# A change to a kernel

A Trainium2 kernel in raw Bass. Each change is traced through the code before it is run; then its result is given, and at the end why.

## The inputs

From the reference program:

~~~python
D_MODEL = 1024
BATCH = 1
SEQ = 256
DEPTH = 2
CTX_LEN = 256
GRID_W = 64
HEAD_DIM = 64
N_HEADS = 8
N_KV_HEADS = 2
GQA = N_HEADS // N_KV_HEADS
ATTN_WIDTH = N_HEADS * HEAD_DIM
KV_WIDTH = N_KV_HEADS * HEAD_DIM
WINDOW = 128
ATTN_BLOCK = 128
ATTN_SCALE = HEAD_DIM ** -0.5
ROPE_BASE = 10000.0
CONV_WIDTH = D_MODEL // 4
GM_WIDTH = D_MODEL // 4
GM_GROUPS = 4
GM_HEAD = GM_WIDTH // GM_GROUPS
CHUNK = 128
MIX_WIDTH = ATTN_WIDTH + CONV_WIDTH + GM_WIDTH
IN_WIDTH = ATTN_WIDTH + 2 * KV_WIDTH + 3 * CONV_WIDTH + 2 * GM_WIDTH
SPLIT_POINTS = (ATTN_WIDTH,
                ATTN_WIDTH + KV_WIDTH,
                ATTN_WIDTH + 2 * KV_WIDTH,
                ATTN_WIDTH + 2 * KV_WIDTH + CONV_WIDTH,
                ATTN_WIDTH + 2 * KV_WIDTH + 2 * CONV_WIDTH,
                ATTN_WIDTH + 2 * KV_WIDTH + 3 * CONV_WIDTH,
                ATTN_WIDTH + 2 * KV_WIDTH + 3 * CONV_WIDTH + GM_WIDTH)
N_GROUPS = 4
EXP_PER_GROUP = 8
TOP_K = 2
MOE_BLOCK = 128
def setup_inputs(seed=0):
    out = dict(first_inputs(seed))
    for name, value in second_inputs(seed + 1).items():
        if name != "x":
            out[name + "_2"] = value
    return out
def setup_inputs(seed=0):
    import zlib
    import numpy as np
    out = dict(_drawn_inputs(seed))
    spreads = {}
    factors = {'attn_sink': 8.0,
     'gm_bs': 5.396,
     'b_rg': 6.98,
     'b_re': 3.906,
     'swa_sinks_2': 8.0,
     'ssm_norm_w_2': 3.565,
     'norm_xq_w_2': 8.0,
     'norm_mem_w_2': 8.0}
    for name, (base, spread) in spreads.items():
        noise = np.random.default_rng([zlib.crc32(name.encode()), seed]).standard_normal(out[name].shape)
        drawn = base * np.exp(spread * noise) if base else spread * noise
        out[name] = __import__('jax').numpy.asarray(drawn.astype(out[name].dtype))
    for name, factor in factors.items():
        out[name] = (out[name] * factor).astype(out[name].dtype)
    return out
~~~

## The kernel

This version passes the check below. Parts that the changes do not touch are left out, as marked.

~~~python
from collections import defaultdict
from contextlib import ExitStack
import numpy as np
import concourse.bass as bass
from concourse import mybir
F32 = mybir.dt.float32
I32 = mybir.dt.int32
ALU = mybir.AluOpType
ACT = mybir.ActivationFunctionType
AX = mybir.AxisListType.X
P = 128
D = 1024
DC = D // P
DEPTH = 2
NX = 2
NH, HD, NKV = 8, 64, 2
GQA = NH // NKV
E = 32
NG, EPG = 4, 8
ALPHA = (2 * DEPTH) ** 0.25
EPS = 1e-6
QSCALE = HD ** -0.5
MEM_QSCALE = 256 ** -0.5
RING = 4
TILE = DC * 512
UNROLL = 4
OVERFLOW = tuple((2 * n - 1) // (P + 1) for n in (4 * P, 2 * P))
ADA_TILES, IN_TILES, OUT_TILES = 12, 4, 2
IN2_TILES, OUT2_TILES, MEM_TILES = 12, 4, 8
_C = {}
# ... lines 31 to 37 left out
CONST_W = _o
# ... lines 39 to 43 left out
    def put(name, v):
        v = np.asarray(v, np.float32)
        c[:, _C[name]:_C[name] + v.shape[1]] = v
# ... lines 47 to 60 left out
        row = (pos // 64).astype(np.float32)[:, None] * fr
# ... lines 62 to 72 left out
def build(nc, d):
    with ExitStack() as ctx:
        program(nc, d, ctx)
def program(nc, d, ctx):
    def sb(name, shape, dt=F32):
        return ctx.enter_context(nc.sbuf_tensor(name, shape, dt))
    def sem(name):
        return ctx.enter_context(nc.semaphore(name))
    cst = sb("cst", [P, CONST_W])
    ring = sb("ring", [P, RING, DC, 512])
    S = sb("S", [P, 4, D])
    hb = sb("hb", [P, 4, D])
    hT = sb("hT", [P, 4 * D])
    modB = sb("modB", [P, 4, D])
    lnB = sb("lnB", [P, 2, D])
    small = sb("small", [P, 1024])
    cact = sb("cact", [P, DC, 2])
    slot_tok = sb("slot_tok", [P, E + OVERFLOW[0]], I32)
    dest = sb("dest", [P, 4, 2], I32)
    gates = sb("gates", [P, 2, 4])
    ovid = sb("ovid", [P, 9], I32)
    idcol = sb("idcol", [P, 2], I32)
    SCR = 15000
    scr = sb("scr", [P, SCR])
    ps = ctx.enter_context(nc.psum_tensor("ps", [P, 8, 512], F32))
    def const(name, w=P, off=0):
        return cst[:, _C[name] + off:_C[name] + off + w]
    ident = const("ident")
    iota = const("iota")
    class Carve:
        def __init__(self, start=0):
            self.at = start
        def __call__(self, *shape):
            n = int(np.prod(shape))
            v = scr[:, self.at:self.at + n]
            self.at += n
            assert self.at <= SCR, self.at
            if len(shape) == 2:
                v = v.rearrange("p (a b) -> p a b", a=shape[0])
            if len(shape) == 3:
                v = v.rearrange("p (a b c) -> p a b c", a=shape[0], b=shape[1])
            return v
    hT8 = hT[:, :].rearrange("p (c t) -> p c t", c=DC)
    hT16 = hT[:, :].rearrange("p (c t) -> p c t", c=16)
    cv = Carve()
    sbuf_s = cv(2, 512)
    sbuf_p = cv(2, 512)
    sbuf_pT = cv(2, 4, 128)
    attn_end = cv.at
    cv = Carve()
    mrow = cv(6144)
    badr = cv(6144)
    cv = Carve(attn_end)
    ropet = cv(512)
    vA = cv(4, 128)
# ... lines 128 to 131 left out
    ccT = cv(512)
    uT = cv(2, 2, 258)
    gmw = cv(4, 128)
    cv = Carve()
    xg = cv(2, D)
    xgT = cv(2, DC, 128)
    eb = cv(2, 512)
    gbuf = cv(2, 512)
    gT = cv(2, 4, 128)
# ... lines 141 to 143 left out
    cv = Carve()
# ... lines 145 to 151 left out
    sc0 = cv(32)
    sc1 = cv(32)
    ovx = cv(32)
    bo = [cv(4, 41), cv(4, 41)]
    R = [cv(4, 128), cv(4, 128)]
    ov3 = cv(8, 32)
    ov4 = cv(8, 32)
    idxf = cv(41)
    cv = Carve()
    yg = [cv(2, D), cv(2, D)]
    cv = Carve(attn_end)
# ... lines 163 to 173 left out
    cv = Carve(attn_end)
# ... lines 175 to 181 left out
    W = sbuf_s
# ... lines 183 to 191 left out
        def __init__(self):
            self.at = 0
        def __call__(self, n):
            v = small[:, self.at:self.at + n]
            self.at += n
            assert self.at <= 1024
            return v
# ... lines 199 to 222 left out
    cbB = col(12)
    ce = col(16).rearrange("p (c x) -> p c x", c=8)
    ov1 = col(8)
    mod_d = nc.dram_tensor("mod_scratch", (2, 6 * D), F32, kind="Internal").ap()
    tok_d = nc.dram_tensor("tok_scratch", (512, D), F32, kind="Internal").ap()
    ys_d = nc.dram_tensor("ys_scratch", ((E + OVERFLOW[0]) * P, D), F32, kind="Internal").ap()
    ring_full = [sem(f"ring_full{i}") for i in range(RING)]
# ... lines 230 to 235 left out
    bada_in = sem("bada_in")
    rows_out = sem("rows_out")
    mod_in = sem("mod_in")
    rows_ready = sem("rows_ready")
    mod_used = sem("mod_used")
    c_exp, c_ready = sem("c_exp"), sem("c_ready")
# ... lines 242 to 250 left out
    idx_ready = sem("idx_ready")
    tok_ready = sem("tok_ready")
    comb_in = [sem("comb_in0"), sem("comb_in1")]
# ... lines 254 to 258 left out
    m_h1, m_h3 = sem("m_h1"), sem("m_h3")
    m_e = sem("m_e")
    m_g = sem("m_g")
    m_gt, m_ge = sem("m_gt"), sem("m_ge")
    m_y, m_ye = sem("m_y"), sem("m_ye")
# ... lines 264 to 269 left out
    def acc(n):
        return ps[:, n % 4, :]
    def tpb(n):
        return ps[:, 4 + n % 2, :]
    def scb(n):
        return ps[:, 6 + n % 2, :]
    SEG_A = ADA_TILES + IN_TILES + OUT_TILES
    SEG_B = IN2_TILES + OUT2_TILES + MEM_TILES
# ... lines 278 to 295 left out
    def par_a(l, k):
        return 16 * (10 * l + k)
    def par_b(l, k):
        return 16 * (20 + 12 * l + k)
    block = ctx.enter_context(nc.Block())
    @block.tensor
    def _(pe):
        T = defaultdict(int)
        mm = nc.tensor.matmul
        def acc_bank():
            if T["acc"] >= 4:
                pe.wait_ge(acc_free, T["acc"] - 3)
            T["acc"] += 1
            return acc(T["acc"] - 1)
        def tp_bank():
            if T["tp"] >= 2:
                pe.wait_ge(tp_free, T["tp"] - 1)
            T["tp"] += 1
            return tpb(T["tp"] - 1)
        def sc_bank():
            if T["sc"] >= 2:
                pe.wait_ge(sc_free, T["sc"] - 1)
            T["sc"] += 1
            return scb(T["sc"] - 1)
        def tile(g):
            pe.wait_ge(ring_full[g % RING], 16 * (g // RING + 1))
            return ring[:, g % RING, :, :]
        def release(g):
            released[g] = (acc_free, T["acc"])
        def need(name, s, n=1):
            T[name] += n
            pe.wait_ge(s, T[name])
        def turn(chunks):
            bank = tp_bank()
            for i, c in enumerate(chunks):
                last = nc.tensor.transpose(bank[:, i * P:(i + 1) * P], c, ident)
            last.then_inc(tp_full, 1)
        def turn_rows(t, src, n):
            for c in range(0, n, 4):
                turn([src[:, (c + i) * P:(c + i + 1) * P] for i in range(min(4, n - c))])
        def rows_times(lhs, w, cols, n=DC):
            bank = acc_bank()
            for c in range(n):
                last = mm(bank[:, 0:cols], lhs(c), w(c), start=(c == 0), stop=(c == n - 1))
            last.then_inc(acc_full, 1)
# ... lines 341 to 359 left out
        def gqa_score(qT, kT, lo, hi):
            def score(n, h):
                bank = sc_bank()
                o = HD * (h % 2)
                mm(bank[:, 0:hi(n) - lo(n)], qT[o:o + HD, h // 2, n * P:(n + 1) * P],
                   kT[o:o + HD, h // GQA, lo(n):hi(n)], start=True, stop=True).then_inc(sc_full, 1)
            return score
        pe.wait_ge(const_in, 16 * 3)
        for l in range(DEPTH):
            g = baseA[l]
            nt = 4 if l < DEPTH - 1 else NX
            if l == 0:
                pe.wait_ge(c_ready, 1)
            for j in range(ADA_TILES):
                w = tile(g)
                bank = acc_bank()
                for c in range(DC):
                    last = mm(bank[0:2, :], cact[:, c, :], w[:, c, :], start=(c == 0), stop=(c == DC - 1))
                last.then_inc(acc_full, 1)
                release(g)
                g += 1
# ... lines 381 to 468 left out
            def turn_tokens(u, landed):
                pe.wait_ge(m_xg[u], landed)
                for j in range(2):
                    for i in range(4):
                        c = 4 * j + i
                        last = nc.tensor.transpose(ps[:, 4 + j, i * P:(i + 1) * P],
                                                   xg[:, u, c * P:(c + 1) * P], ident)
                    last.then_inc(m_xt, 1)
            turn_tokens(0, 16 * (gpar_before[l][0] + 1))
            with pe.Fori(0, E // UNROLL) as i:
                for u in range(UNROLL):
                    p = u % 2
                    def moe_tile(k):
                        q = G0 + 3 * u + k
                        pe.wait_ge(ring_full[q % RING], i * 48 + 16 * (q // RING + 1))
                        return ring[:, q % RING, :, :]
                    b = i * UNROLL + (B0 + u)
                    pe.wait_ge(m_xe, i * (2 * UNROLL) + 2 * (X0 + u + 1))
                    w = moe_tile(0)
                    for c in range(DC):
                        last = mm(ps[:, p, :], xgT[:, p, c, :], w[:, c, :], start=(c == 0), stop=(c == DC - 1))
                    last.then_inc(m_h1, 1)
                    w = moe_tile(1)
                    for c in range(DC):
                        last = mm(ps[:, 2 + p, :], xgT[:, p, c, :], w[:, c, :], start=(c == 0), stop=(c == DC - 1))
                    last.then_inc(m_h3, 1)
                    turn_tokens(1 - p, i * 32 + 16 * (gpar_before[l][1 - p] + (u + 1) // 2 + 1))
                    pe.wait_ge(m_g, b + 1)
                    for c in range(4):
                        last = nc.tensor.transpose(ps[:, p, c * P:(c + 1) * P], gbuf[:, p, c * P:(c + 1) * P], ident)
                    last.then_inc(m_gt, 1)
                    w = moe_tile(2).rearrange("p (k n) x -> p k (n x)", n=2)
                    pe.wait_ge(m_ge, b + 1)
                    for n in range(2):
                        for c in range(4):
                            last = mm(ps[:, 6 + n, :], gT[:, p, c, :], w[:, c, n * 512:(n + 1) * 512],
                                      start=(c == 0), stop=(c == 3))
                    last.then_inc(m_y, 1)
            pe.wait_ge(m_xe, 2 * (X0 + E + 1))
            pe.wait_ge(m_ye, B0 + E)
            o = ov[l]
            slots = [(G0 + 3 * E + k) % RING for k in range(3)]
            pe.wait_ge(idx_ready, l + 1)
            n_over = pe.value_load(ovid[0:1, 8:9], min_val=0, max_val=8)
            with pe.If(n_over > 0):
# ... lines 514 to 540 left out
        for l in range(DEPTH):
# ... lines 542 to 546 left out
            pe.wait_ge(tp_free, T["tp"])
            def rows(cols, off=0):
                nonlocal g
                w = tile(g)
                for t in range(NX):
                    rows_times(lambda c: hT16[:, off + c, t * P:(t + 1) * P], lambda c: w[:, c, 0:cols], cols)
                release(g)
                g += 1
            def cols_T(off=0):
                nonlocal g
                w = tile(g)
                for m in range(0, 4, 2):
                    bank = acc_bank()
                    for q in range(2):
                        for c in range(DC):
                            last = mm(bank[:, q * 256:(q + 1) * 256], w[:, c, (m + q) * P:(m + q + 1) * P],
                                      hT16[:, off + c, :], start=(c == 0), stop=(c == DC - 1))
                    last.then_inc(acc_full, 1)
                release(g)
                g += 1
# ... lines 567 to 592 left out
            mm(bank[:, 72:80], const("ones"), spf[:, 0, 0:8], start=True, stop=False)
            mm(bank[:, 72:80], const("uincl"), spf[:, 1, 0:8], start=False, stop=True).then_inc(acc_full, 1)
            def fox_score(n, h):
                bank = sc_bank()
                o = HD * (h % 2)
                mm(bank[:, 0:256], qbT[o:o + HD, h // 2, n * P:(n + 1) * P], kbT[o:o + HD, h // 2, :],
                   start=True, stop=False)
                mm(bank[:, 0:256], spf[:, 0, h:h + 1].to_broadcast([P, P]), const("uincl", 256),
                   start=False, stop=False)
                mm(bank[:, 0:256], spf[:, 1, h:h + 1].to_broadcast([P, P]), const("z0", 256),
                   start=False, stop=True).then_inc(sc_full, 1)
            attention([(n, h) for n in range(NX) for h in range(NH)], fox_score,
                      lambda n, h, k: vbB[:, k, h * HD:(h + 1) * HD], 2, HD)
# ... lines 606 to 621 left out
            def decay(i):
                t, q4 = i // 4, i % 4
                bank = sc_bank()
                for q in range(4):
                    h = 4 * q4 + q
                    last = mm(bank[:, q * P:(q + 1) * P], dta[:, t, h:h + 1].to_broadcast([P, P]),
                              const("uincl"), start=True, stop=True)
                last.then_inc(sc_full, 1)
            decay(0)
            decay(1)
            for i in range(8):
# ... lines 633 to 643 left out
                if q4 % 2 == 1:
                    last.then_inc(acc_full, 1)
                    if t == 1:
                        bank = acc_bank()
                        need("v", v_ready) if q4 == 1 else None
                        mm(bank, xc[:, 10 + q4 // 2, P:2 * P], stT[:, q4 // 2, :],
                           start=True, stop=True).then_inc(acc_full, 1)
            for t in range(NX):
                need("h", h_ready)
# ... lines 653 to 678 left out
            def mem_score(n, h):
                bank = sc_bank()
                for k in range(2):
                    last = mm(bank[:, 0:256], qmT[:, 2 * h + k, n * P:(n + 1) * P], kmT[:, 2 * h + k, :],
                              start=(k == 0), stop=(k == 1))
                last.then_inc(sc_full, 1)
# ... lines 685 to 695 left out
    def _(sp_):
# ... lines 697 to 699 left out
        def slot(g):
            if g >= RING:
                s, v = released[g - RING]
                sp_.wait_ge(s, v)
            return ring[:, g % RING, :, :].rearrange("p c n -> p (c n)")
        def dense(src, n, g):
            for i in range(n):
                dst = slot(g + i)
                sp_.dma_start(dst, src[i]).then_inc(ring_full[(g + i) % RING], 16)
        for l in range(DEPTH):
# ... lines 710 to 712 left out
            with sp_.Fori(0, E // UNROLL - 1) as i:
                for j in range(3 * UNROLL):
                    q = j - RING
                    s = (m_h1, m_h3, m_y)[q % 3]
                    sp_.wait_ge(s, i * UNROLL + (B0 + UNROLL + q // 3 + 1))
                    sp_.dma_start(ring[:, (G0 + j) % RING, :, :].rearrange("p c n -> p (c n)"),
                                  d["moe"][l][i * (3 * UNROLL) + (3 * UNROLL + j)]).then_inc(ring_full[(G0 + j) % RING], 16)
            o = ov[l]
            sp_.wait_ge(idx_ready, l + 1)
            n_over = sp_.value_load(ovid[0:1, 8:9], min_val=0, max_val=8)
            with sp_.If(n_over > 0):
                sp_.wait_ge(m_y, B0 + E)
                for j in range(OVERFLOW[l]):
                    if j > 0:
# ... lines 727 to 738 left out
    def _(pool):
        T = defaultdict(int)
        def load(dst, src, s):
            pool.dma_start(dst, src).then_inc(s, 16)
        def used(n=1):
            T["used"] += n
            pool.wait_ge(mod_used, T["used"])
        for p in range(2):
            load(idcol[0:1, p:p + 1], d["consts"].bitcast(I32)[0:1, 0:1], m_yw[p])
        for l in range(DEPTH):
            nt = 4 if l < DEPTH - 1 else NX
            if l > 0:
                pool.wait_ge(phase, 2 * (2 * l))
            load(badr[0:2, :], d["b_ada"][l:l + 1, :].to_broadcast([2, 6 * D]), bada_in)
            if l == 0:
                load(cact[:, :, :].rearrange("p a b -> p (a b)"), d["cpack"], bada_in)
            load(snk, d["attn_sink"][l:l + 1, :].to_broadcast([P, NH]), par_in)
# ... lines 756 to 759 left out
            for half in range(2):
                T["rr"] += 1
                pool.wait_ge(rows_ready, T["rr"])
                sl = slice(half * 3 * D, (half + 1) * 3 * D)
                T["ro"] += 16
                pool.dma_start(mod_d[:, sl], mrow[0:2, sl]).then_inc(rows_out, 16)
                pool.wait_ge(rows_out, T["ro"])
                if half == 0:
                    for r in range(2):
                        for k in range(2):
                            load(modB[:, 2 * r + k, :],
                                 mod_d[r:r + 1, k * D:(k + 1) * D].to_broadcast([P, D]), mod_in)
            load(gmw.rearrange("p a b -> p (a b)"), d["gm_ws"][l], par_in)
            used()
            for r in range(2 if nt == 4 else 1):
                load(modB[:, r, :], mod_d[r:r + 1, 2 * D:3 * D].to_broadcast([P, D]), mod_in)
            used()
            for r in range(2 if nt == 4 else 1):
                for k in range(2):
                    load(modB[:, 2 * r + k, :],
                         mod_d[r:r + 1, (3 + k) * D:(4 + k) * D].to_broadcast([P, D]), mod_in)
            load(lnB[:, 0, :], d["ln2_g"][l:l + 1, :].to_broadcast([P, D]), par_in)
            load(lnB[:, 1, :], d["ln2_b"][l:l + 1, :].to_broadcast([P, D]), par_in)
            pool.wait_ge(phase, 2 * (2 * l + 1))
# ... lines 784 to 789 left out
                T["to"] += 16
            used()
            for r in range(2 if nt == 4 else 1):
                load(modB[:, r, :], mod_d[r:r + 1, 5 * D:6 * D].to_broadcast([P, D]), mod_in)
            pool.wait_ge(tok_out, T["to"])
            pool.wait_ge(idx_ready, l + 1)
            B0, X0 = blocks_before[l], gathers_before[l]
            nc.gpsimd.tensor_copy(idcol[:, 0:1], slot_tok[:, 0:1]).then_inc(pool_step, 1)
            pool.wait_ge(pool_step, X0 + 1)
            pool.indirect_dma_start(xg[:, 0, :], None, tok_d,
                                    bass.IndirectOffsetOnAxis(ap=idcol[:, 0:1], axis=0)).then_inc(m_xg[0], 16)
            with pool.Fori(0, E // UNROLL) as i:
                for u in range(UNROLL):
                    p = (u + 1) % 2
                    pool.wait_ge(m_xt, i * (2 * UNROLL) + 2 * (X0 + u + 1))
                    nc.gpsimd.tensor_copy(idcol[:, p:p + 1],
                                          slot_tok[:, bass.ds(i * UNROLL + (u + 1), 1)]).then_inc(pool_step, 1)
                    pool.wait_ge(pool_step, i * UNROLL + (X0 + u + 2))
                    pool.nop(nofuse=True)
                    pool.indirect_dma_start(xg[:, p, :], None, tok_d,
                                            bass.IndirectOffsetOnAxis(ap=idcol[:, p:p + 1], axis=0)
                                            ).then_inc(m_xg[p], 16)
                    pool.wait_ge(m_ye, i * UNROLL + (B0 + u + 1))
                    pool.dma_start(ys_d[bass.ds(i * (UNROLL * P) + u * P, P), :],
                                   ysb[:, u % 2, :]).then_inc(m_yw[u % 2], 16)
# ... lines 815 to 822 left out
            with pool.If(n_over > 0):
                with pool.Fori(0, OVERFLOW[l]) as j:
                    nc.gpsimd.tensor_copy(idcol[:, 0:1], slot_tok[:, bass.ds(j + E, 1)]).then_inc(o["ids"], 1)
                    pool.wait_ge(o["ids"], j + 1)
                    pool.nop(nofuse=True)
# ... lines 828 to 830 left out
                    pool.wait_ge(o["y_copied"], j + 1)
                    pool.dma_start(ys_d[bass.ds(j * P + E * P, P), :], ysb[:, 0, :]).then_inc(o["y_out"], 16)
                    pool.wait_ge(o["y_out"], j * 16 + 16)
            for t in range(nt):
                if t >= 2:
                    T["cu"] += 1
                    pool.wait_ge(comb_used, T["cu"])
                for k in range(2):
                    pool.indirect_dma_start(yg[k][:, t % 2, :], None, ys_d,
                                            bass.IndirectOffsetOnAxis(ap=dest[:, t, k:k + 1], axis=0)
                                            ).then_inc(comb_in[t % 2], 16)
        for l in range(DEPTH):
            pool.wait_ge(phase, 2 * (4 + 2 * l))
            load(lnB[:, 0, :], d["norm_mix_w_2"][l:l + 1, :].to_broadcast([P, D]), par_in)
# ... lines 845 to 859 left out
    def _(act):
        T = defaultdict(int)
        A = nc.scalar.activation
        def copy_turned(out, n, scale=None):
            T["tp"] += 1
            act.wait_ge(tp_full, T["tp"])
            src = tpb(T["tp"] - 1)[:, 0:n * P].rearrange("p (c x) -> p c x", c=n)
            A(out, src, ACT.Copy, scale=1.0 if scale is None else scale).then_inc(tp_free, 1)
        def for_dve(f):
            T["d2a"] += 1
            act.wait_ge(dve_to_act, T["d2a"])
            f().then_inc(act_to_dve, 1)
        def attention(units, nk, nkc, sink, heads):
            for i, (n, h) in enumerate(units):
                T["nm"] += 1
                act.wait_ge(nm_ready, T["nm"])
                A(sbuf_p[:, i % 2, 0:nk], sbuf_s[:, i % 2, 0:nk], ACT.Exp, bias=nm[:, n, h:h + 1],
                  accum_out=rsum[:, n, h:h + 1]).then_inc(p_ready, 1)
                copy_turned(sbuf_pT[:, i % 2, 0:nkc, :], nkc)
                if sink and h == heads - 1:
                    for_dve(lambda: A(esk, esk, ACT.Exp))
        def leave():
            for_dve(lambda: A(mx[:, 1:2], mx[:, 1:2], ACT.Copy))
            act.wait_ge(act_to_dve, T["d2a"])
            act.sem_inc(phase, 1)
        for l in range(DEPTH):
            nt = 4 if l < DEPTH - 1 else NX
            if l == 0:
                act.wait_ge(const_in, 48)
                act.dma_start(ys_d[E * P:, :].rearrange("(b p) n -> p b n", p=P),
                              cst[:, 0:D].unsqueeze(1).to_broadcast([P, OVERFLOW[0], D])).then_inc(ys_init, 16)
                act.wait_ge(bada_in, 32)
                A(ce, cact[:, :, :], ACT.Exp, scale=-1.0).then_inc(c_exp, 1)
            for t in range(4):
                for c in (0, 4):
# ... lines 895 to 915 left out
            def token_copies(p, job):
                for j in range(2):
                    act.wait_ge(m_xt, job + j)
                    A(xgT[:, p, 4 * j:4 * j + 4, :], ps[:, 4 + j, :].rearrange("p (c x) -> p c x", c=4),
                      ACT.Copy).then_inc(m_xe, 1)
            act.wait_ge(idx_ready, l + 1)
            token_copies(0, 2 * X0 + 1)
            with act.Fori(0, E // UNROLL) as i:
                for u in range(UNROLL):
                    p = u % 2
                    b = i * UNROLL + (B0 + u)
                    act.wait_ge(m_h1, b + 1)
                    A(eb[:, p, :], ps[:, p, :], ACT.Silu).then_inc(m_e, 1)
                    token_copies(1 - p, i * (2 * UNROLL) + (2 * (X0 + u + 1) + 1))
                    act.wait_ge(m_gt, b + 1)
                    A(gT[:, p, :, :], ps[:, p, :].rearrange("p (c x) -> p c x", c=4), ACT.Copy).then_inc(m_ge, 1)
            o = ov[l]
            n_over = act.value_load(ovid[0:1, 8:9], min_val=0, max_val=8)
            with act.If(n_over > 0):
                with act.Fori(0, OVERFLOW[l]) as j:
                    act.wait_ge(o["turned"], j + 1)
                    for q in range(2):
                        last = A(xgT[:, 0, 4 * q:4 * q + 4, :], ps[:, 4 + q, :].rearrange("p (c x) -> p c x", c=4),
                                 ACT.Copy)
                    last.then_inc(o["rows_T"], 1)
                    act.wait_ge(o["h13"], j + 1)
                    A(eb[:, 0, :], ps[:, 0, :], ACT.Silu).then_inc(o["silu"], 1)
                    act.wait_ge(o["gated_turned"], j + 1)
                    A(gT[:, 0, :, :], ps[:, 0, :].rearrange("p (c x) -> p c x", c=4),
                      ACT.Copy).then_inc(o["gated_T"], 1)
            for_dve(lambda: A(rstd[:, 0:nt], rstd[:, 0:nt], ACT.Sqrt))
            leave()
        def silu(buf):
            for_dve(lambda: A(buf, buf, ACT.Silu))
# ... lines 950 to 991 left out
    def _(dve):
        T = defaultdict(int)
        V = nc.vector
        def step(ins):
            T["dve"] += 1
            ins.then_inc(dve_step, 1)
            dve.wait_ge(dve_step, T["dve"])
        def go(ins):
            T["dve"] += 1
            ins.then_inc(dve_step, 1)
        def done():
            dve.wait_ge(dve_step, T["dve"])
        def tell(ins, s):
            T[s.name] += 1
            ins.then_inc(s, 1)
            dve.wait_ge(s, T[s.name])
        def tt(out, a, b, op):
            return V.tensor_tensor(out, a, b, op)
        def ts(out, a, s1, s2, op0, op1=None):
            if op1 is None:
                return V.tensor_scalar(out, a, s1, None, op0)
            return V.tensor_scalar(out, a, s1, s2, op0, op1)
        def stt(out, a, s, b, op0, op1):
            return V.scalar_tensor_tensor(out=out, in0=a, scalar=s, in1=b, op0=op0, op1=op1)
        def acc_job():
            T["acc"] += 1
            dve.wait_ge(acc_full, T["acc"])
            return acc(T["acc"] - 1)
        def read(ins):
            tell(ins, acc_free)
        def by_act(ins=None):
            if ins is None:
                ins = V.tensor_copy(mx[:, 1:2], mx[:, 0:1])
            ins.then_inc(dve_to_act, 1)
            T["a2d"] += 1
            dve.wait_ge(act_to_dve, T["a2d"])
# ... lines 1028 to 1046 left out
            def close(n, hq):
                if hq == 0:
                    if sink:
                        step(tt(esk, snk, nm[:, n, 0:heads], ALU.add))
                        by_act()
                        step(tt(rsum[:, n, 0:heads], rsum[:, n, 0:heads], esk, ALU.add))
                    step(V.reciprocal(rinv[:, n, 0:heads], rsum[:, n, 0:heads]))
                bank = acc_job().rearrange("p (h x) -> p h x", h=per)
                finish(n, hq, bank, rinv[:, n, hq * per:(hq + 1) * per].unsqueeze(2).to_broadcast([P, per, hw]))
# ... lines 1056 to 1082 left out
        def layer_norm(nt, src, width):
            for t in range(nt):
                for c in range(0, width, 512):
                    k = c // 512
                    step(V.bn_stats(bst[:, 6 * k:6 * k + 6], src(t)[:, c:min(width, c + 512)]))
                step(V.bn_aggr(mv[:, t, :], bst[:, 0:6 * ((width + 511) // 512)]))
            by_act(ts(rstd[:, 0:nt], mv[:, 0:nt, 1], EPS, None, ALU.add))
            step(V.reciprocal(rstd[:, 0:nt], rstd[:, 0:nt]))
        def norm_affine(nt):
            layer_norm(nt, lambda t: S[:, t, :], D)
            for t in range(nt):
                go(ts(S[:, t, :], S[:, t, :], mv[:, t, 0:1], rstd[:, t:t + 1], ALU.subtract, ALU.mult))
            done()
            for k, op in ((0, ALU.mult), (1, ALU.add)):
                for t in range(nt):
                    go(tt(S[:, t, :], S[:, t, :], lnB[:, k, :], op))
                done()
        def rms(src, scratch):
            for t in range(NX):
                step(tt(scratch(t), src(t), src(t), ALU.mult))
                step(V.tensor_reduce(rstd[:, t:t + 1], scratch(t), AX, ALU.add))
            by_act(ts(rstd[:, 0:NX], rstd[:, 0:NX], 1.0 / D, EPS, ALU.mult, ALU.add))
            step(V.reciprocal(rstd[:, 0:NX], rstd[:, 0:NX]))
        def leave():
            by_act()
            dve.sem_inc(phase, 1)
            T["phase"] += 2
            dve.wait_ge(phase, T["phase"])
        def modulate(nt, s):
            for t in range(nt):
                r = 2 * (t // 2)
                step(stt(hb[:, t, :], modB[:, r + 1, :], 1.0, S[:, t, :], ALU.add, ALU.mult))
                tell(tt(hb[:, t, :], hb[:, t, :], modB[:, r, :], ALU.add), s)
        step(V.memset(mx[:, :], 0.0))
        step(V.memset(small[:, 1023:1024], 0.0))
        dve.wait_ge(c_exp, 1)
        step(ts(ce, ce, 1.0, None, ALU.add))
        step(V.reciprocal(ce, ce))
        tell(tt(cact[:, :, :], cact[:, :, :], ce, ALU.mult), c_ready)
        dve.wait_ge(const_in, 48)
        for l in range(DEPTH):
            nt = 4 if l < DEPTH - 1 else NX
            dve.wait_ge(bada_in, 16 * (2 + l))
            for j in range(ADA_TILES):
                bank = acc_job()
                c = slice(j * 512, (j + 1) * 512)
                read(tt(mrow[0:2, c], bank[0:2, :], badr[0:2, c], ALU.add))
                if j % 6 == 5:
                    tell(V.tensor_copy(mx[0:1, 1:2], mx[0:1, 0:1]), rows_ready)
            T["mod"] += 16 * 4
            dve.wait_ge(mod_in, T["mod"])
            modulate(4, h_ready)
            tell(V.tensor_copy(mx[0:1, 1:2], mx[0:1, 0:1]), mod_used)
            dve.wait_ge(rows_out, 32 * (l + 1))
            for t in range(nt):
                bank = acc_job()
                q3 = hb[:, t, 0:512].rearrange("p (h x) -> p h x", h=NH)
# ... lines 1140 to 1185 left out
            def put_rows(n, hq, bank, inv):
                read(tt(hb[:, n, 0:512].rearrange("p (h x) -> p h x", h=NH), bank, inv, ALU.mult))
                tell(V.tensor_copy(mx[:, 1:2], mx[:, 0:1]), h_ready)
# ... lines 1189 to 1202 left out
            T["mod"] += 16 * (nt // 2)
            dve.wait_ge(mod_in, T["mod"])
            for j in range(OUT_TILES):
                c = slice(j * 512, (j + 1) * 512)
# ... lines 1207 to 1213 left out
            T["mod"] += 16 * 2 * (nt // 2)
            dve.wait_ge(mod_in, T["mod"])
            for t in range(nt):
                r = 2 * (t // 2)
# ... lines 1218 to 1226 left out
            def bc(v, n):
                return v[:, 0:nt].unsqueeze(2).to_broadcast([P, nt, n])
            def io(n, off=0):
                return iota[:, off:off + n].unsqueeze(1).to_broadcast([P, nt, n])
            def first_max(out, val, m, tmp, tmp1, n):
                step(V.tensor_reduce(m[:, 0:nt], val, AX, ALU.max))
                step(tt(tmp, val, bc(m, n), ALU.is_equal))
                step(ts(tmp, tmp, -64.0, None, ALU.mult))
                step(tt(tmp, tmp, io(n), ALU.add))
                step(V.tensor_reduce(tmp1[:, 0:nt], tmp, AX, ALU.min))
                step(tt(out, tmp, bc(tmp1, n), ALU.is_equal))
# ... lines 1238 to 1265 left out
            for m in (2, 3):
                step(ts(sc0, cnt, float(m * P + 1), None, ALU.is_ge))
                step(tt(nov, nov, sc0, ALU.add))
            step(V.tensor_copy(sc0, nov))
            a, b = sc0, sc1
            k = 1
            while k < E:
# ... lines 1273 to 1288 left out
            for k, o in enumerate((oh1, oh2)):
# ... lines 1290 to 1305 left out
                step(tt(x, x, q, ALU.mult))
                step(tt(x, x, e, ALU.add))
                step(stt(w_, x, float(P), r, ALU.mult, ALU.add))
                step(V.tensor_copy(dest[:, 0:nt, k], w_))
                step(tt(R[k][:, 0:nt, :], io(P), bc(rt[5], P), ALU.is_equal))
                step(tt(bo[k][:, 0:nt, 0:nb], io(nb), bc(rt[8], nb), ALU.is_equal))
                step(tt(bo[k][:, 0:nt, 0:nb], bo[k][:, 0:nt, 0:nb],
# ... lines 1313 to 1318 left out
            with dve.Fori(0, E // UNROLL) as i:
                for u in range(UNROLL):
                    p = u % 2
                    b = i * UNROLL + (B0 + u)
                    dve.wait_ge(m_e, b + 1)
                    dve.wait_ge(m_h3, b + 1)
                    tt(gbuf[:, p, :], ps[:, 2 + p, :], eb[:, p, :], ALU.mult).then_inc(m_g, 1)
                    dve.wait_ge(m_y, b + 1)
                    dve.wait_ge(m_yw[p], i * 32 + 16 * ((B0 + u) // 2 + 1))
                    V.tensor_copy(ysb[:, p, :].rearrange("p (n x) -> p n x", n=2), ps[:, 6:8, :]).then_inc(m_ye, 1)
            o = ov[l]
            n_over = dve.value_load(ovid[0:1, 8:9], min_val=0, max_val=8)
            with dve.If(n_over > 0):
                with dve.Fori(0, OVERFLOW[l]) as j:
                    dve.wait_ge(o["silu"], j + 1)
                    tt(gbuf[:, 0, :], ps[:, 2, :], eb[:, 0, :], ALU.mult).then_inc(o["gated"], 1)
                    dve.wait_ge(o["y"], j + 1)
                    V.tensor_copy(ysb[:, 0, :].rearrange("p (n x) -> p n x", n=2),
                                  ps[:, 6:8, :]).then_inc(o["y_copied"], 1)
            T["mod"] += 16 * (nt // 2)
            dve.wait_ge(mod_in, T["mod"])
            for t in range(nt):
                T["cin", t % 2] += 32
                dve.wait_ge(comb_in[t % 2], T["cin", t % 2])
                y0, y1 = yg[0][:, t % 2, :], yg[1][:, t % 2, :]
                step(ts(y0, y0, gates[:, 0, t:t + 1], None, ALU.mult))
# ... lines 1345 to 1428 left out
            def put_a(n, hq, bank, inv):
                out = mixB[:, n, 0:512].rearrange("p (h x) -> p h x", h=NH)
                read(tt(out, bank, inv, ALU.mult))
                step(tt(mixB[:, n, 0:512], mixB[:, n, 0:512], gaB[:, n, :], ALU.mult))
# ... lines 1433 to 1438 left out
            def put_b(n, hq, bank, inv):
                out = mixB[:, n, 512:1024].rearrange("p (h x) -> p h x", h=NH)
                read(tt(out, bank, inv, ALU.mult))
                step(tt(mixB[:, n, 512:1024], mixB[:, n, 512:1024], gbB[:, n, :], ALU.mult))
# ... lines 1443 to 1520 left out
            def put_m(n, hq, bank, inv):
                out = mixB[:, n, hq * 512:(hq + 1) * 512].rearrange("p (h x) -> p h x", h=2)
                read(tt(out, bank, inv, ALU.mult))
                if hq == 1:
                    tell(V.tensor_copy(mx[:, 1:2], mx[:, 0:1]), h_ready)
# ... lines 1526 to 1538 left out
def _tile(w):
    out = np.zeros((P, DC, 512), w.dtype)
    out[:, :, :w.shape[1]] = w.reshape(DC, P, -1).transpose(1, 0, 2)
    return out.reshape(P, TILE)
def _cols(w, n=512):
    return [_tile(w[:, i:i + n]) for i in range(0, w.shape[1], n)]
# ... lines 1545 to 1584 left out
def kernel(**inputs):
# ... lines 1586 to 1589 left out
    for name, v in _layout({k: np.asarray(v) for k, v in inputs.items()}).items():
        v = np.ascontiguousarray(v)
        arrays[f"in_{name}"] = v
        d[name] = nc.dram_tensor(f"in_{name}", v.shape, mybir.dt.from_np(v.dtype), kind="ExternalInput").ap()
    d["out"] = nc.dram_tensor("out_0", (NX * P, D), F32, kind="ExternalOutput").ap()
# ... lines 1595 to 1598 left out
~~~

## The check

Each version is built for the chip and then run in the instruction-level simulator with its race detector on. The run must end, and the outputs must be finite and agree with the reference within bounds. A version can fail by a data race, a semaphore race, a deadlock, NaN or inf, wrong values, a read of memory that it has not written, or a refusal by the build. The simulator fills memory that was never written with NaN and refuses most reads of bytes that still belong to an earlier tile.

## Change 1, to the kernel above

~~~diff
--- before.py
+++ after.py
@@ -88,11 +88,12 @@
     small = sb("small", [P, 1024])
     cact = sb("cact", [P, DC, 2])
     slot_tok = sb("slot_tok", [P, E + OVERFLOW[0]], I32)
-    dest = sb("dest", [P, 4, 2], I32)
+    dest = sb("dest", [P, 4, 2, 2], I32)
+    wide = sb("wide", [P, E], I32)
     gates = sb("gates", [P, 2, 4])
     ovid = sb("ovid", [P, 9], I32)
     idcol = sb("idcol", [P, 2], I32)
-    SCR = 15000
+    SCR = 14900
     scr = sb("scr", [P, SCR])
     ps = ctx.enter_context(nc.psum_tensor("ps", [P, 8, 512], F32))
     def const(name, w=P, off=0):
@@ -119,9 +120,6 @@
     sbuf_p = cv(2, 512)
     sbuf_pT = cv(2, 4, 128)
     attn_end = cv.at
-    cv = Carve()
-    mrow = cv(6144)
-    badr = cv(6144)
     cv = Carve(attn_end)
     ropet = cv(512)
     vA = cv(4, 128)
@@ -132,6 +130,8 @@
     ccT = cv(512)
     uT = cv(2, 2, 258)
     gmw = cv(4, 128)
+    cact32 = cv(DC, 32)
+    mst = cv(ADA_TILES, P)
     cv = Carve()
     xg = cv(2, D)
     xgT = cv(2, DC, 128)
@@ -152,6 +152,7 @@
     sc0 = cv(32)
     sc1 = cv(32)
     ovx = cv(32)
+    nar = cv(32)
     bo = [cv(4, 41), cv(4, 41)]
     R = [cv(4, 128), cv(4, 128)]
     ov3 = cv(8, 32)
@@ -223,7 +224,7 @@
     cbB = col(12)
     ce = col(16).rearrange("p (c x) -> p c x", c=8)
     ov1 = col(8)
-    mod_d = nc.dram_tensor("mod_scratch", (2, 6 * D), F32, kind="Internal").ap()
+    mod_d = nc.dram_tensor("mod_scratch", (DEPTH, 2, 6 * D), F32, kind="Internal").ap()
     tok_d = nc.dram_tensor("tok_scratch", (512, D), F32, kind="Internal").ap()
     ys_d = nc.dram_tensor("ys_scratch", ((E + OVERFLOW[0]) * P, D), F32, kind="Internal").ap()
     ring_full = [sem(f"ring_full{i}") for i in range(RING)]
@@ -374,7 +375,9 @@
                 w = tile(g)
                 bank = acc_bank()
                 for c in range(DC):
-                    last = mm(bank[0:2, :], cact[:, c, :], w[:, c, :], start=(c == 0), stop=(c == DC - 1))
+                    for q in range(4):
+                        last = mm(bank[32 * q:32 * q + 32, 0:P], cact32[:, c, :], w[:, c, q * P:(q + 1) * P],
+                                  start=(c == 0), stop=(c == DC - 1))
                 last.then_inc(acc_full, 1)
                 release(g)
                 g += 1
@@ -474,6 +477,22 @@
                         last = nc.tensor.transpose(ps[:, 4 + j, i * P:(i + 1) * P],
                                                    xg[:, u, c * P:(c + 1) * P], ident)
                     last.then_inc(m_xt, 1)
+            def products(bank, w, n, cols, lhs, is_wide):
+                half = cols // 2
+                for c in range(n):
+                    for q in range(2 if not is_wide or cols > 512 else 1):
+                        if not is_wide:
+                            out = ps[64 * q:64 * q + 64, bank + (q if cols > 512 else 0),
+                                     0 if cols > 512 else half * q:half if cols > 512 else half * (q + 1)]
+                            last = mm(out, lhs(c)[:, 0:64], w(c)[:, half * q:half * (q + 1)],
+                                      start=(c == 0), stop=(c == n - 1))
+                        elif cols > 512:
+                            last = mm(ps[:, bank + q, :], lhs(c), w(c)[:, half * q:half * (q + 1)],
+                                      start=(c == 0), stop=(c == n - 1))
+                        else:
+                            last = mm(ps[:, bank, :], lhs(c), w(c), start=(c == 0), stop=(c == n - 1))
+                return last
+            pe.wait_ge(idx_ready, l + 1)
             turn_tokens(0, 16 * (gpar_before[l][0] + 1))
             with pe.Fori(0, E // UNROLL) as i:
                 for u in range(UNROLL):
@@ -484,26 +503,36 @@
                         return ring[:, q % RING, :, :]
                     b = i * UNROLL + (B0 + u)
                     pe.wait_ge(m_xe, i * (2 * UNROLL) + 2 * (X0 + u + 1))
-                    w = moe_tile(0)
-                    for c in range(DC):
-                        last = mm(ps[:, p, :], xgT[:, p, c, :], w[:, c, :], start=(c == 0), stop=(c == DC - 1))
-                    last.then_inc(m_h1, 1)
-                    w = moe_tile(1)
-                    for c in range(DC):
-                        last = mm(ps[:, 2 + p, :], xgT[:, p, c, :], w[:, c, :], start=(c == 0), stop=(c == DC - 1))
-                    last.then_inc(m_h3, 1)
+                    w = (moe_tile(0), moe_tile(1))
+                    is_wide = pe.value_load(wide[0:1, bass.ds(i * UNROLL + u, 1)], min_val=0, max_val=1)
+                    def up(flag):
+                        for k, (bank, done) in enumerate(((p, m_h1), (2 + p, m_h3))):
+                            products(bank, lambda c: w[k][:, c, :], DC, 512, lambda c: xgT[:, p, c, :],
+                                     flag).then_inc(done, 1)
+                    with pe.If(is_wide > 0):
+                        up(True)
+                    with pe.Else():
+                        up(False)
                     turn_tokens(1 - p, i * 32 + 16 * (gpar_before[l][1 - p] + (u + 1) // 2 + 1))
                     pe.wait_ge(m_g, b + 1)
-                    for c in range(4):
-                        last = nc.tensor.transpose(ps[:, p, c * P:(c + 1) * P], gbuf[:, p, c * P:(c + 1) * P], ident)
-                    last.then_inc(m_gt, 1)
-                    w = moe_tile(2).rearrange("p (k n) x -> p k (n x)", n=2)
-                    pe.wait_ge(m_ge, b + 1)
-                    for n in range(2):
+                    w2_ = moe_tile(2).rearrange("p (k n) x -> p k (n x)", n=2)
+                    def down(flag):
                         for c in range(4):
-                            last = mm(ps[:, 6 + n, :], gT[:, p, c, :], w[:, c, n * 512:(n + 1) * 512],
-                                      start=(c == 0), stop=(c == 3))
-                    last.then_inc(m_y, 1)
+                            if flag:
+                                last = nc.tensor.transpose(ps[:, p, c * P:(c + 1) * P],
+                                                           gbuf[:, p, c * P:(c + 1) * P], ident)
+                            else:
+                                r = slice(64 * (c // 2), 64 * (c // 2) + 64)
+                                last = nc.tensor.transpose(ps[:, p, c * P:c * P + 64],
+                                                           gbuf[r, p, c * P:(c + 1) * P], ident[r, r])
+                        last.then_inc(m_gt, 1)
+                        pe.wait_ge(m_ge, b + 1)
+                        products(6, lambda c: w2_[:, c, :], 4, D, lambda c: gT[:, p, c, :],
+                                 flag).then_inc(m_y, 1)
+                    with pe.If(is_wide > 0):
+                        down(True)
+                    with pe.Else():
+                        down(False)
             pe.wait_ge(m_xe, 2 * (X0 + E + 1))
             pe.wait_ge(m_ye, B0 + E)
             o = ov[l]
@@ -749,7 +778,9 @@
             nt = 4 if l < DEPTH - 1 else NX
             if l > 0:
                 pool.wait_ge(phase, 2 * (2 * l))
-            load(badr[0:2, :], d["b_ada"][l:l + 1, :].to_broadcast([2, 6 * D]), bada_in)
+            bada = d["b_ada"][l:l + 1, :].rearrange("a (n j x) -> a j n x", n=ADA_TILES, j=4)
+            for j in range(4):
+                load(mst[32 * j:32 * j + 32, :, :], bada[:, j, :, :].to_broadcast([32, ADA_TILES, P]), bada_in)
             if l == 0:
                 load(cact[:, :, :].rearrange("p a b -> p (a b)"), d["cpack"], bada_in)
             load(snk, d["attn_sink"][l:l + 1, :].to_broadcast([P, NH]), par_in)
@@ -760,24 +791,26 @@
             for half in range(2):
                 T["rr"] += 1
                 pool.wait_ge(rows_ready, T["rr"])
-                sl = slice(half * 3 * D, (half + 1) * 3 * D)
-                T["ro"] += 16
-                pool.dma_start(mod_d[:, sl], mrow[0:2, sl]).then_inc(rows_out, 16)
+                sl = slice(half * ADA_TILES // 2, (half + 1) * ADA_TILES // 2)
+                for r in range(2):
+                    load(mod_d[l, r].rearrange("(n j x) -> j n x", n=ADA_TILES, j=4)[:, sl, :],
+                         mst[r:P:32, sl, :], rows_out)
+                T["ro"] += 32
                 pool.wait_ge(rows_out, T["ro"])
                 if half == 0:
                     for r in range(2):
                         for k in range(2):
                             load(modB[:, 2 * r + k, :],
-                                 mod_d[r:r + 1, k * D:(k + 1) * D].to_broadcast([P, D]), mod_in)
+                                 mod_d[l, r:r + 1, k * D:(k + 1) * D].to_broadcast([P, D]), mod_in)
             load(gmw.rearrange("p a b -> p (a b)"), d["gm_ws"][l], par_in)
             used()
             for r in range(2 if nt == 4 else 1):
-                load(modB[:, r, :], mod_d[r:r + 1, 2 * D:3 * D].to_broadcast([P, D]), mod_in)
+                load(modB[:, r, :], mod_d[l, r:r + 1, 2 * D:3 * D].to_broadcast([P, D]), mod_in)
             used()
             for r in range(2 if nt == 4 else 1):
                 for k in range(2):
                     load(modB[:, 2 * r + k, :],
-                         mod_d[r:r + 1, (3 + k) * D:(4 + k) * D].to_broadcast([P, D]), mod_in)
+                         mod_d[l, r:r + 1, (3 + k) * D:(4 + k) * D].to_broadcast([P, D]), mod_in)
             load(lnB[:, 0, :], d["ln2_g"][l:l + 1, :].to_broadcast([P, D]), par_in)
             load(lnB[:, 1, :], d["ln2_b"][l:l + 1, :].to_broadcast([P, D]), par_in)
             pool.wait_ge(phase, 2 * (2 * l + 1))
@@ -790,7 +823,7 @@
                 T["to"] += 16
             used()
             for r in range(2 if nt == 4 else 1):
-                load(modB[:, r, :], mod_d[r:r + 1, 5 * D:6 * D].to_broadcast([P, D]), mod_in)
+                load(modB[:, r, :], mod_d[l, r:r + 1, 5 * D:6 * D].to_broadcast([P, D]), mod_in)
             pool.wait_ge(tok_out, T["to"])
             pool.wait_ge(idx_ready, l + 1)
             B0, X0 = blocks_before[l], gathers_before[l]
@@ -836,9 +869,11 @@
                     T["cu"] += 1
                     pool.wait_ge(comb_used, T["cu"])
                 for k in range(2):
-                    pool.indirect_dma_start(yg[k][:, t % 2, :], None, ys_d,
-                                            bass.IndirectOffsetOnAxis(ap=dest[:, t, k:k + 1], axis=0)
-                                            ).then_inc(comb_in[t % 2], 16)
+                    for h in range(2):
+                        pool.indirect_dma_start(yg[k][:, t % 2, h * 512:(h + 1) * 512], None,
+                                                ys_d.rearrange("r (h n) -> (r h) n", h=2),
+                                                bass.IndirectOffsetOnAxis(ap=dest[:, t, k, h:h + 1], axis=0)
+                                                ).then_inc(comb_in[t % 2], 16)
         for l in range(DEPTH):
             pool.wait_ge(phase, 2 * (4 + 2 * l))
             load(lnB[:, 0, :], d["norm_mix_w_2"][l:l + 1, :].to_broadcast([P, D]), par_in)
@@ -888,7 +923,7 @@
                 act.wait_ge(const_in, 48)
                 act.dma_start(ys_d[E * P:, :].rearrange("(b p) n -> p b n", p=P),
                               cst[:, 0:D].unsqueeze(1).to_broadcast([P, OVERFLOW[0], D])).then_inc(ys_init, 16)
-                act.wait_ge(bada_in, 32)
+                act.wait_ge(bada_in, 80)
                 A(ce, cact[:, :, :], ACT.Exp, scale=-1.0).then_inc(c_exp, 1)
             for t in range(4):
                 for c in (0, 4):
@@ -1118,22 +1153,22 @@
         dve.wait_ge(c_exp, 1)
         step(ts(ce, ce, 1.0, None, ALU.add))
         step(V.reciprocal(ce, ce))
-        tell(tt(cact[:, :, :], cact[:, :, :], ce, ALU.mult), c_ready)
+        step(tt(ce, cact[:, :, :], ce, ALU.mult))
+        tell(V.tensor_copy(cact32[:, :, :].rearrange("p c (r i) -> p c r i", i=2),
+                           ce.unsqueeze(2).to_broadcast([P, DC, 16, 2])), c_ready)
         dve.wait_ge(const_in, 48)
         for l in range(DEPTH):
             nt = 4 if l < DEPTH - 1 else NX
-            dve.wait_ge(bada_in, 16 * (2 + l))
+            dve.wait_ge(bada_in, 16 * (5 + 4 * l))
             for j in range(ADA_TILES):
                 bank = acc_job()
-                c = slice(j * 512, (j + 1) * 512)
-                read(tt(mrow[0:2, c], bank[0:2, :], badr[0:2, c], ALU.add))
+                read(tt(mst[:, j, :], bank[:, 0:P], mst[:, j, :], ALU.add))
                 if j % 6 == 5:
                     tell(V.tensor_copy(mx[0:1, 1:2], mx[0:1, 0:1]), rows_ready)
             T["mod"] += 16 * 4
             dve.wait_ge(mod_in, T["mod"])
             modulate(4, h_ready)
             tell(V.tensor_copy(mx[0:1, 1:2], mx[0:1, 0:1]), mod_used)
-            dve.wait_ge(rows_out, 32 * (l + 1))
             for t in range(nt):
                 bank = acc_job()
                 q3 = hb[:, t, 0:512].rearrange("p (h x) -> p h x", h=NH)
@@ -1266,6 +1301,9 @@
             for m in (2, 3):
                 step(ts(sc0, cnt, float(m * P + 1), None, ALU.is_ge))
                 step(tt(nov, nov, sc0, ALU.add))
+            step(ts(sc0, cnt, 65.0, None, ALU.is_ge))
+            step(V.tensor_copy(wide[:, :], sc0))
+            step(ts(nar, sc0, -1.0, 1.0, ALU.mult, ALU.add))
             step(V.tensor_copy(sc0, nov))
             a, b = sc0, sc1
             k = 1
@@ -1306,7 +1344,13 @@
                 step(tt(x, x, q, ALU.mult))
                 step(tt(x, x, e, ALU.add))
                 step(stt(w_, x, float(P), r, ALU.mult, ALU.add))
-                step(V.tensor_copy(dest[:, 0:nt, k], w_))
+                step(ts(w_, w_, 2.0, None, ALU.mult))
+                step(V.tensor_copy(dest[:, 0:nt, k, 0], w_))
+                step(tt(ta, nar.unsqueeze(1).to_broadcast([P, nt, E]), o, ALU.mult))
+                step(V.tensor_reduce(q, ta, AX, ALU.add))
+                step(stt(w_, q, 128.0, w_, ALU.mult, ALU.add))
+                step(ts(w_, w_, 1.0, None, ALU.add))
+                step(V.tensor_copy(dest[:, 0:nt, k, 1], w_))
                 step(tt(R[k][:, 0:nt, :], io(P), bc(rt[5], P), ALU.is_equal))
                 step(tt(bo[k][:, 0:nt, 0:nb], io(nb), bc(rt[8], nb), ALU.is_equal))
                 step(tt(bo[k][:, 0:nt, 0:nb], bo[k][:, 0:nt, 0:nb],
@@ -1338,7 +1382,7 @@
             T["mod"] += 16 * (nt // 2)
             dve.wait_ge(mod_in, T["mod"])
             for t in range(nt):
-                T["cin", t % 2] += 32
+                T["cin", t % 2] += 64
                 dve.wait_ge(comb_in[t % 2], T["cin", t % 2])
                 y0, y1 = yg[0][:, t % 2, :], yg[1][:, t % 2, :]
                 step(ts(y0, y0, gates[:, 0, t:t + 1], None, ALU.mult))
~~~

### Trace

1. The hunks, in the diff's order:
- `dest` becomes [P,4,2,2], `wide` [P,32] I32 is new, and `SCR` drops from 15000 to 14900.
- `mrow` and `badr` (0..12288 of scr) go. `cact32` (256 floats) and `mst` (1536 floats) follow `gmw`. `nar` is new in the routing carve.
- `mod_d` gains a layer dimension.
- The ada matmul becomes four 32-row column tiles in one bank.
- `products`, a PE wait on `idx_ready`, and wide/narrow branches for up, transposes and down on banks p, 2+p, 6, 7.
- Pool: bias loads, `rows_out` stores, modB loads from `mod_d[l, ...]`, half-row combine gathers.
- ACT waits for `bada_in` 80.
- DVE: `cact32` built, bias add into `mst`, a `rows_out` wait removed, `wide`/`nar`, doubled `dest`, `comb_in` 64.

2. Space. `dest` adds 32 bytes per partition and `wide` 128, while scr gives back 400, so the total falls by 240. The scr assert needs every carve to be at most 14900. The layer-A carve starts at 3072. Its printed members (512+512+512+1032+512) with the new 1792 reach 7944 before the unprinted lines 128 to 131. The sum cannot be formed.

3. Ada matmul. `cact32` column m = 2r+i holds `ce[:, c, i]`, from `ce.unsqueeze(2).to_broadcast([P, DC, 16, 2])`. Output partition 32q+m therefore holds stream m%2, columns n*512+q*128+x. With c=0, q=0..3, each `start` clears its own 32-partition quadrant only. The Trainium skill's PSUM page puts the zero region at bank × written quadrants, so four open groups in one bank do not disturb each other. All 128 partitions of columns 0:128 are written before `read(tt(mst[:, j, :], bank[:, 0:P], ...))`.

4. Bias layout. `rearrange("a (n j x) -> a j n x")` puts column n*512+j*128+x at partitions 32j.., index [n, x]. It matches step 3. Stores use `mst[r:P:32, sl, :]`, partitions r, 32+r, 64+r, 96+r, stepped in dim 0, into `"(n j x) -> j n x"`. Slices are 0:6 and 6:12, since `half * ADA_TILES // 2` is 0 then 6.

5. Counts. `bada_in`: four loads and cpack give 80 for l=0 and 144 for l=1. ACT waits 80, and DVE waits 16*(5+4l) = 80, 144. `rows_out` gains 32 per half and Pool waits for T["ro"] 32, 64, 96, 128. They agree.

6. Does the removed `dve.wait_ge(rows_out, 32 * (l + 1))` leave a hazard? It kept layer-A buffers from overwriting `mrow` while it was being stored. Now `mst` sits in the same carve after `gmw`, disjoint from those buffers. Pool waits for `rows_out` in full before its next modB loads, and DVE waits for `mod_in` from those loads before residual and MoE work. Later overlaps are ordered after the stores.

7. Does `cact32` survive layer 0? It is written once, before `c_ready`, and read again by PE for l=1, yet it lives in scr. The MoE carve starts at 0: xg 2048, xgT 2048, eb, gbuf, gT 1024 each make 7168, plus `ysb` of 2048 (used as two 1024-wide rows) is 9216. `cact32` starts at 6152 plus lines 128 to 131. Those must hold at least `qT` (four chunks of 512) and `kT` (two chunks), bringing it to 9224 if both are placed there. Lines 128 to 131 and 141 to 143 are left out, so this stays an open risk, not a finding.

8. Narrow up, expert with at most 64 rows. cols=512, half=256: q=0 writes ps[0:64, p, 0:256] and q=1 writes ps[64:128, p, 256:512]. The start flags touch quadrants 0-1 and 2-3 separately. The last matmul carries `m_h1` or `m_h3`. Matmuls complete in program order, so one increment is enough. Both branches increment once, so later counts are the same.

9. Stale quadrants. ACT applies Silu to all of ps[:, p, :], and DVE multiplies all of bank 2+p. Banks 0-3 were filled by projections of 512 columns after ada. Is the unneeded half used? The narrow transposes read `gbuf[r, p, c*P:(c+1)*P]` with r = 0:64 for c=0,1 and 64:128 for c=2,3, exactly the valid parts. The stale part never feeds back, so it cannot grow.

10. Narrow transposes: input [64,128], identity `ident[r, r]` (64×64 on the same partitions), output [128,64] at cP:cP+64. ACT copies all columns, and `products` takes `lhs(c)[:, 0:64]`. For c=1 to c=2 the row tile changes from rows 0-63 to 64-127, both writing bank p, all quadrants, with no wait. The Trainium skill's PSUM page says that two TensorE writes from different row tiles in one bank × quadrant can collide on the chip. Whether the simulator's detector models this within one engine's in-order queue is not shown. This is a real hazard on silicon and a possible B.

11. Narrow down: ps[0:64, 6, :] and ps[64:128, 7, :]. DVE copies both banks whole, so ps[64:128, 6] and ps[0:64, 7] are stale at block 0. Banks 6 and 7 are the score banks. `sbuf_pT` has four 128-column chunks, while the later blocks use 256 keys, so layer-A attention appears to write 512 columns. Lines of `attention` are left out. If so, the stale data is finite, and it is never gathered.

12. Destination. r = block*128+pos, ys viewed as half rows: half 0 is 2r. Narrow half 1 sits at partition pos+64: 2(r+64)+1 = 2r+129. The code gives 2r + 128*nar + 1. For wide, 2r+1. Overflow blocks need cnt > 128, where nar is 0. The largest index is below 2*41*128 = 10496, exact in fp32. Overwriting `q` and `ta` comes after `x*q` was consumed. `bc(rt[8])` is presumably the block number and lines 1290-1305 are left out.

13. `sc0` holds cnt>=65, `wide` copies it and `nar` is 1 minus it, then `sc0` is reloaded from `nov`, each under `step`. PE waits `idx_ready, l + 1` before `value_load`, so `wide` has landed. Layer 1's rewrite follows DVE's waits on `m_y` for all 32 experts, each issued after its load.

14. Ring. `moe_tile(1)` is awaited before h1 of block b. Its slot needs tile 3b+1-4 = 3(b-1), released by `m_h1` of b-1. `moe_tile(2)` needs `m_h3` of b-1. At b = 0, a middle b = 13 and b = 31 both were already issued, so no cycle forms. Banks 6-7 are reused after `m_g` b+1, which DVE issues after its previous ysb copy.

15. Combine: two k and two halves give 64 per t on `comb_in[t % 2]`, matching `+= 64`. Gathers fill 0:512 and 512:1024.

16. Weighing. No certain failure was traced. The riskiest new access is the pair of row tiles writing bank p in step 10, followed by `cact32` persistence in scr. The addressing of the narrow result is closed by `stt(w_, q, 128.0, w_, ...)`. The forecast is a pass, with a bank conflict as the main alternative.

Verdict before the run: it passes the check (chance of passing: 66 in 100).

### Result

The version failed with a data race.

~~~text
PsumBankConflict: PSUM bank conflict (core 0): PE WRITE(ps) and the earlier PE WRITE(ps) both use PSUM bank 0, partitions 0-31, and nothing orders them: the earlier instruction is PE instruction #1048 and engine PE is only synchronized with PE instructions through #1038. PSUM collision: two Tensor Engine matmuls from different row tiles (stationary operands at SBUF partitions 0 and 64, tiling mode 64x128) write the same PSUM bank quadrant (partitions 0-127 and 0-127) without ordering. The PE array runs different row tiles of one tiling mode concurrently; on trn2 this is NRT error 1004 (PSUM_COLLISION) at 4 or more fp32 columns per matmul and silently wrong sums at 1-2 columns.
Prior Instruction I-1431 :  PE Matmult out=[dt.float32@ps_set+128:[[4096, 128], [1, 64]]] in=[dt.float32@cst_set:[[2180, 64], [1, 64]], dt.float32@scr_set+5248:[[14900, 64], [1, 128]]] start_tensor_calc=True stop_tensor_calc=True is_transpose=True tile_size=(64, 128) tile_position=(0, 0) 
Current Instruction I-1432 :  PE Matmult out=[dt.float32@ps_set+256:[[4096, 128], [1, 64]]] in=[dt.float32@cst_set+139584:[[2180, 64], [1, 64]], dt.float32@scr_set+958976:[[14900, 64], [1, 128]]] start_tensor_calc=True stop_tensor_calc=True is_transpose=True tile_size=(64, 128) tile_position=(64, 0) 
~~~

## Trying a fix

Step 10 found it: I-1431 is the transpose for c=1 (tile_position (0, 0)), I-1432 the one for c=2 (tile_position (64, 0)), both into bank 0 for p=0. A completion wait between them, counted alike in both branches, keeps the narrow layout.

~~~diff
--- before.py
+++ after.py
@@ -262,4 +262,5 @@
     m_g = sem("m_g")
     m_gt, m_ge = sem("m_gt"), sem("m_ge")
+    m_half = sem("m_half")
     m_y, m_ye = sem("m_y"), sem("m_ye")
     m_yw = [sem("m_yw0"), sem("m_yw1")]
@@ -526,4 +527,7 @@
                                 last = nc.tensor.transpose(ps[:, p, c * P:c * P + 64],
                                                            gbuf[r, p, c * P:(c + 1) * P], ident[r, r])
+                            if c == 1:
+                                last.then_inc(m_half, 1)
+                                pe.wait_ge(m_half, b + 1)
                         last.then_inc(m_gt, 1)
                         pe.wait_ge(m_ge, b + 1)
~~~

The second row tile now starts only after c=1 has completed. Both branches add one to `m_half` per block, so `b + 1` holds across layers, and the overflow path leaves it alone. One more semaphore is spent. Later row-tile changes are separated by `m_ge`. Still open are the place of `cact32` in scr at l=1 and the copies of stale halves in banks 6 and 7, which the first fault may have hidden. Chance of passing: 71 in 100.

The patched version passed the check.

The run confirms that the wait on `m_half` orders the two row tiles, which cures the fault; the patched version was not run on a chip. That `b + 1` is the right count in layer 1 rests on `blocks_before`, whose lines are left out; the waits on `m_g` and `m_ge` use the same count. `if c == 1` also applies when `flag` is true: the increment keeps `b + 1` valid there, but that wait is not needed. No other place to mend shows in the printed code.

## Why change 1 failed

The Trainium skill's PSUM page gives the rule: TensorE writes from different row tiles of one tiling mode into one bank × quadrant can collide, and software has to order them. Before the change each transpose took all 128 partitions of `gbuf`, so there was only one row tile. The hazard is real on a chip: the page reports error 1004 at 4 or more fp32 columns, and these writes have 64. This kernel was not run on a chip.

The trace in hindsight. Step 10 named the right pair and called it "a real hazard on silicon", but left open as "not shown" whether the detector models it "within one engine's in-order queue". Step 16 forecast a pass over it. The rule cited in step 10 is about two writes of that one engine, so in-order completion, used soundly in step 8 for a single increment, could not close it. Any expert with at most 64 rows takes this branch, so the hazard did not depend on a rare schedule.

Step 9's claim that projections had filled banks 0-3 with 512 columns was asserted, not traced. The `cact32` overlap feared in step 7 and the stale halves of step 11 concern code that the patched version keeps unchanged, and it passed.

To carry over. When a change splits matmuls or transposes by input partitions (such as 0:64 and 64:128), check that different row tiles of one tiling mode never write the same PSUM bank quadrant without a wait or an explicit drain between them. TensorE queue order does not close that question.
